# A change to a kernel

A Trainium2 kernel in raw Bass. Each change is traced through the code before it is run; then its result is given, and at the end why.

## The inputs

From the reference program:

~~~python
D_MODEL = 1024
BATCH = 1
SEQ = 256
DEPTH = 1
DEC_BATCH = 8
DEC_SEQ = 4
PAST_LEN = 1024
PAGE_SIZE = 128
MIX_W = D_MODEL
POOL_W = MIX_W // 2
POOL_WINDOWS = (2, 4, 8, 16)
N_POOL_GROUPS = 4
POOL_GW = POOL_W // N_POOL_GROUPS
POOL_STATE = 15
ATT_W = MIX_W - POOL_W
HEAD_DIM = 128
N_HEADS = ATT_W // HEAD_DIM
IDX_HEADS = 8
IDX_DIM = 64
TOPK_MAX = 256
ROPE_THETA = 10000.0
Q_BLOCK = 128
N_KEYS = 128
N_EXPERTS = N_KEYS * N_KEYS
PEER_HEADS = 8
PEER_TOPK = 16
PEER_QDIM = 256
PEER_HALF = PEER_QDIM // 2
PEER_BLOCK = 128
EPS = 1e-6
SPLIT_SIZES = (POOL_W, N_HEADS * HEAD_DIM, HEAD_DIM, HEAD_DIM, IDX_HEADS * IDX_DIM, IDX_DIM, IDX_HEADS)
IN_W = POOL_W + N_HEADS * HEAD_DIM + 2 * HEAD_DIM + IDX_HEADS * IDX_DIM + IDX_DIM + IDX_HEADS
kernel_name = "hybrid_pool_dsa_peer_step"
_drawn_inputs = setup_inputs
def setup_inputs(seed: int = 0) -> dict:
    key = jax.random.key(seed)
    ks = jax.random.split(key, 24)
    f32 = jnp.float32
    n_pages = PAST_LEN // PAGE_SIZE
    n_used = DEC_BATCH * n_pages
    n_pool = (n_used * 5 + 3) // 4
    nrm = lambda k, shape, s: jax.random.normal(k, shape, f32) * s
    perm = jax.random.permutation(ks[0], n_pool)[:n_used]
    return {
        "x_prompt": nrm(ks[1], (BATCH, SEQ, D_MODEL), 1.0),
        "x_sample": nrm(ks[2], (DEC_BATCH, DEC_SEQ, D_MODEL), 1.0),
        "cache_k": nrm(ks[3], (DEPTH, n_pool, PAGE_SIZE, HEAD_DIM), 1.0),
        "cache_v": nrm(ks[4], (DEPTH, n_pool, PAGE_SIZE, HEAD_DIM), 1.0),
        "cache_ik": nrm(ks[5], (DEPTH, n_pool, PAGE_SIZE, IDX_DIM), 1.0),
        "state_pool": nrm(ks[6], (DEPTH, DEC_BATCH, POOL_STATE, POOL_W), 1.0),
        "page_table": perm.reshape(DEC_BATCH, n_pages).astype(jnp.int32),
        "norm1_g": 1.0 + nrm(ks[7], (DEPTH, D_MODEL), 0.02),
        "w_in": nrm(ks[8], (DEPTH, D_MODEL, IN_W), D_MODEL ** -0.5),
        "q_norm_g": 1.0 + nrm(ks[9], (DEPTH, HEAD_DIM), 0.02),
        "k_norm_g": 1.0 + nrm(ks[10], (DEPTH, HEAD_DIM), 0.02),
        "w_pool": nrm(ks[11], (DEPTH, N_POOL_GROUPS, POOL_GW, POOL_GW), POOL_GW ** -0.5),
        "pool_scale": 1.0 + nrm(ks[12], (DEPTH, POOL_W), 0.1),
        "w_o": nrm(ks[13], (DEPTH, MIX_W, D_MODEL), MIX_W ** -0.5),
        "norm2_g": 1.0 + nrm(ks[14], (DEPTH, D_MODEL), 0.02),
        "w_pq": nrm(ks[15], (DEPTH, D_MODEL, PEER_HEADS * PEER_QDIM), D_MODEL ** -0.5),
        "sub_keys": nrm(ks[16], (DEPTH, PEER_HEADS, 2, N_KEYS, PEER_HALF), PEER_HALF ** -0.5),
        "expert_u": nrm(ks[17], (DEPTH, N_EXPERTS, D_MODEL), D_MODEL ** -0.5),
        "expert_v": nrm(ks[18], (DEPTH, N_EXPERTS, D_MODEL), 0.35),
    }
def setup_inputs(seed=0):
    import zlib
    import numpy as np
    out = dict(_drawn_inputs(seed))
    spreads = {}
    factors = {'q_norm_g': 5.968, 'norm2_g': 2.8}
    for name, (base, spread) in spreads.items():
        noise = np.random.default_rng([zlib.crc32(name.encode()), seed]).standard_normal(out[name].shape)
        drawn = base * np.exp(spread * noise) if base else spread * noise
        out[name] = __import__('jax').numpy.asarray(drawn.astype(out[name].dtype))
    for name, factor in factors.items():
        out[name] = (out[name] * factor).astype(out[name].dtype)
    return out
~~~

## The kernel

This version passes the check below. Parts that the changes do not touch are left out, as marked.

~~~python
from contextlib import ExitStack
import numpy as np
import concourse.bass as bass
from concourse import mybir
ALU = mybir.AluOpType
ACT = mybir.ActivationFunctionType
AX = mybir.AxisListType.X
F32 = mybir.dt.float32
F32R = mybir.dt.float32r
BF16 = mybir.dt.bfloat16
I32 = mybir.dt.int32
U32 = mybir.dt.uint32
P = 128
# ... lines 14 to 19 left out
def shape_constants(SEQ, DB, DS, PAST, NH, HD, IH, ID, NST):
    NT = SEQ + DB * DS
# ... lines 22 to 24 left out
        half = dim // 2
# ... lines 26 to 58 left out
    return dict(c_rope=rope, c_band=band, c_band_state=band_state, c_band_new=band_new, c_causal=causal,
                c_causal_new=causal_new, c_fold=fold, c_own=own, c_ident=np.eye(P, dtype=np.float32), c_iota=iota)
class Named(dict):
    def __init__(self, nc, ctx):
        self.nc, self.ctx = nc, ctx
    def __missing__(self, name):
# ... lines 65 to 71 stand in the diff
    DB, NPG = page_table.shape
    SEQ = k_prompt.shape[2]
    DS = k_sample.shape[2]
    D = x_t.shape[0] * x_t.shape[1]
# ... lines 76 to 82 left out
    NK = keys_t.shape[2]
# ... lines 84 to 88 left out
    KC = D // P
    NS = DB * DS
    NT = SEQ + NS
# ... lines 92 to 105 left out
    ctx = ExitStack()
    psum = ctx.enter_context(nc.psum_tensor("psum", [P, 8, BANK], F32))
# ... lines 108 to 110 left out
    def at(name, off, shape, dt=F32):
        n = int(np.prod(shape[1:])) * (2 if dt == BF16 else 4)
        assert off * 4 + n <= WORDS * 4, (name, off, n, WORDS)
        high[0] = max(high[0], off * 4 + n)
        return nc.alloc_sbuf_tensor_at(name, shape, dt, offset=base + off * 4)
    cur = [0]
    def take(name, shape, dt=F32):
        n = (int(np.prod(shape[1:])) * (2 if dt == BF16 else 4) + 31) // 32 * 8
        t = at(name, cur[0], shape, dt)
        cur[0] += n
        return t
    ident = take("ident", [P, P])
    iota16 = take("iota16", [P, P], BF16)
    gains = take("gains", [P, 2 * KC + NG])
    NU = NK
    iT = take("iT", [P, NT])
    jT = take("jT", [P, NT])
# ... lines 128 to 133 stand in the diff
    w_o_sb = at("w_o_sb", F0, [P, 8, 2, 4, P])
# ... lines 135 to 139 left out
    cur[0] = W0
# ... lines 141 to 155 left out
    cur[0] = W0 + DB * NPG * HD
# ... lines 157 to 159 left out
    diag1 = at("diag1", cur[0] + EARLY * KC * P, [P, IH, P])
    w_slice = take("w_slice", [P, SLICES, KC, P])
    rwork = at("rwork", cur[0], [P, 2, 4, NK])
# ... lines 163 to 168 stand in the diff
    assert cur[0] <= Z0
    cur[0] = Z0
# ... lines 171 to 175 left out
    sq2 = at("sq2", A1, [P, KC, NT])
    h2 = take("h2", [P, KC, NT])
    xT = take("xT", [P, KC, NT])
# ... lines 179 to 181 left out
    cur[0] = F0 + NK * NT
# ... lines 183 to 193 left out
    cur[0] = F0 + NK * NT + 8 * D
# ... lines 195 to 200 left out
    rstd_a = take("rstd_a", [P, NT])
    rstd_b = take("rstd_b", [P, NT])
# ... lines 203 to 206 left out
    cur[0] = F0 + NK * NT + 10 * D
# ... lines 208 to 214 left out
    cur[0] = F0 + NK * NT + 10 * D + 2 * KC * NT
# ... lines 216 to 222 left out
    cur[0] = T0
# ... lines 224 to 228 left out
    cur[0] = Z0 + 2 * RSLOTS * NK
# ... lines 230 to 233 left out
    cur[0] = D0
    si = take("si", [P, 3, RSLOTS, TK], U32)
    fi = take("fi", [P, 3, RH, TK], U32)
    q_tr = take("q_tr", [P, 2, P])
# ... lines 238 to 255 stand in the diff
    sum_ps = psum[:, 0, 3 * P + 3 * RH:3 * P + 6 * RH].rearrange("p (t h) -> p t h", t=3)
    sib_ps = psum[:, 1, 0:RSLOTS * TK].rearrange("p (r a) -> p r a", a=TK)
# ... lines 258 to 265 stand in the diff
        shape = list(a.shape)
        shape[axis] = n
        return a.to_broadcast(shape)
    FRONT = 16
# ... lines 270 to 276 left out
    EXP_AT = 28
# ... lines 278 to 286 stand in the diff
    early_loads = [
        (rope[0:NS, 2, :], c_rope[SEQ:NT, :]), (rope[:, 0:2, :], c_rope[0:SEQ, :].rearrange("(t p) c -> p t c", p=P)),
# ... lines 289 to 298 left out
    def page_loads(eng, first, cache, dst, width, sem, pages_n):
        with eng.Fori(0, pages_n // 4) as i:
            pg = [eng.value_load(pages[0:1, bass.ds(4 * i + (first + u), 1)], min_val=0, max_val=NPOOL - 1)
                  for u in range(4)]
            for u in range(4):
                eng.dma_start(dst[:, bass.ds((4 * i + (first + u)) * width, width)],
                              cache[0, bass.ds(pg[u], 1), :, :].rearrange("a p d -> (a p) d")).then_inc(sem, 16)
# ... lines 306 to 312 stand in the diff
            a = copy(sr[:, t, 4 * q4:4 * q4 + 4, :].rearrange("p a b -> p (a b)"), psum[:, 4 + t, :])
        a.then_inc(S["rs_copied"], 1)
    with nc.Block() as block:
        @block.sync
        def _(sp):
            for k in range(0, KC, 2):
                sp.dma_start(xT[:, k:k + 2, :], x_t[:, k:k + 2, :]).then_inc(S[f"x_in{k // 2}"], 16)
            sp.dma_start(ident[:], c_ident).then_inc(S["ident_in"], 16)
            for k in range(KC):
                sp.dma_start(w_most[:, k], w_in_blocks[k, :, 0:3, :]).then_inc(S[f"w_in_in{k}"], 16)
# ... lines 323 to 384 left out
            def load_u(row, slot):
                sp.dma_start(w_raw[:, slot], expert_ut[bass.ds(row, 1)].rearrange("a p c j -> p (a c) j")
                             ).then_inc(w_in_ring[slot], 16)
            def load_v(row, slot):
                sp.dma_start(w_raw[:, slot].rearrange("p c j -> p (c j)"),
                             v_rows[bass.ds(row, 1)].rearrange("a p d -> (a p) d")).then_inc(w_in_ring[slot], 16)
# ... lines 391 to 395 left out
            for n in range(FRONT):
                sp.wait_ge(S["prod_done"], n + 1)
                load_u(n + RING, n % RING)
                if n % 3 == 1 and n < 9:
# ... lines 400 to 420 stand in the diff
                n = in_.shape[0]
                return pe.transpose(out, in_, ident[0:n, 0:n])
# ... lines 423 to 426 left out
            mm.then_inc(S["ssq_done"], 1)
# ... lines 428 to 440 left out
            for k in range(KC):
                pe.wait_ge(S["hT_ready"], k + 1)
                pe.wait_ge(S[f"w_in_in{k}"], 32)
                for j in range(4):
                    mm = pe.matmul(psum[32 * j:32 * j + 32, 0, 0:ZQ], hT[:, k, SEQ:NT],
                                   w_cols(j, k), start=(k == 0), stop=(k == KC - 1),
                                   tile_position=(0, 32 * j), skip_group_check=True)
# ... lines 448 to 608 left out
            for i, c in enumerate(CHUNKS):
# ... lines 610 to 613 left out
                for k in range(4):
                    mm = pe.matmul(wo_bank(c), w_slice[:, i // 2].rearrange("p (a k) j -> p a k j", a=2)[:, i % 2, k, :],
                                   catT[:, 4 + k, 0:SEQ], start=False, stop=(k == 3), skip_group_check=True)
                mm.then_inc(S["wo_psum"], 1)
# ... lines 618 to 624 stand in the diff
                scores_s(g, q_s, lambda b: kT[:, b, :], lambda b: qkT[:, NH, SEQ + b * DS:SEQ + (b + 1) * DS],
# ... lines 626 to 666 left out
            def sample_values(g):
                pe.wait_ge(S["v_in"], 16 * DB * NPG)
                pe.wait_ge(S["sT_copied"], g + 1)
                for n in range(-1, NPG):
                    for j in range(4):
# ... lines 672 to 674 left out
                        mm = pe.matmul(psum[rows, 6 + g, 0:HD], a, b, start=(n < 0), stop=(n == NPG - 1),
                                       tile_position=(0, 32 * j), skip_group_check=True)
# ... lines 677 to 681 left out
            def sample_wo():
                pe.wait_ge(S["w_o_in"], 16 * KC)
                pe.wait_ge(S["ys_copied"], 2)
                for k in range(KC):
                    for j in range(4):
                        mm = pe.matmul(psum[32 * j:32 * j + 32, 6, 0:2 * P], catT[:, k, SEQ:NT],
                                       w_o_sb[:, 4 * (k // 4) + j, :, k % 4, :], start=(k == 0), stop=(k == KC - 1),
                                       tile_position=(0, 32 * j), skip_group_check=True)
                mm.then_inc(S["wo_s_psum"], 1)
            def sample_wo_t():
                pe.wait_ge(S["wo_rows_copied"], 1)
                for a in range(2):
# ... lines 694 to 703 stand in the diff
            for r in range(1, 11):
# ... lines 705 to 727 left out
            rq(15)
# ... lines 729 to 734 stand in the diff
                    pe.wait_ge(S["rq_s_copied"], i)
                for k in range(KC):
                    for j in range(4):
                        mm = pe.matmul(psum[32 * j:32 * j + 32, 6, 0:P], h2[:, k, SEQ:NT], w_slice[:, j, k, :],
                                       start=(k == 0), stop=(k == KC - 1), tile_position=(0, 32 * j),
                                       skip_group_check=True)
                mm.then_inc(S["rq_s_psum"], 1)
            def rq_s_t(i):
# ... lines 743 to 745 left out
                tr(psum[:, 7, 0:P], q_rows[:, i % 2, :]).then_inc(S["q_tr_psum"], 1)
            def rs_s(i):
                pe.wait_ge(S["q_tr_copied"], i + 1)
                for j in range(4):
                    mm = pe.matmul(psum[32 * i:32 * i + 32, 0, j * NK:(j + 1) * NK],
# ... lines 751 to 765 stand in the diff
            def spread(s, k, free=True):
                pe.wait_ge(S["hot_ready"], k + 1)
                if free:
                    pe.wait_ge(S["g_done"], k - 1)
                for b in range(NB):
                    mm = pe.matmul(psum[:, 6 + s % 2, b * NU:(b + 1) * NU], j_hot[:, s % 2, b, :],
# ... lines 772 to 778 stand in the diff
                prod_u(n % RING, n, n >= RING)
                if n < 12 and n % 3 == 1:
                    rq_s(n // 3)
                if n < 12 and n % 3 == 2:
# ... lines 783 to 788 stand in the diff
            for t in range(3):
# ... lines 790 to 802 left out
            with pe.Fori(G_AT // RING + 1, G_END // RING) as m:
# ... lines 804 to 837 stand in the diff
                return act.activation(out, in_, ACT.Copy)
            for c in range(KC):
                act.wait_ge(S[f"x_in{c // 2}"], 16)
                act.activation(sq[:, c, :], xT[:, c, :], ACT.Square).then_inc(S["sq_ready"], 1)
            act.wait_ge(S["rstd_half"], 1)
            act.activation(rstd_a[:, :], rstd_b[:, :], ACT.Sqrt).then_inc(S["rstd_root"], 1)
# ... lines 844 to 904 left out
            def prompt_exp(t):
# ... lines 906 to 909 left out
                for h in range(NH):
                    src = psum[:, 2, h * K:(h + 1) * K] if t == 0 else psum[:, h // 2, (h % 2) * K:(h % 2 + 1) * K]
                    a = act.activation(prob_p[:, h, 0:K], src,
                                       ACT.Exp, bias=small[:, 28 + 24 * t + h:29 + 24 * t + h], scale=SC,
                                       accum_out=small[:, 32 + 24 * t + h:33 + 24 * t + h])
# ... lines 915 to 936 left out
# ... lines 937 to 944 stand in the diff
                copy(log_s[:, g, 0:PAST], psum[:, big:big + 2, :].rearrange("p a b -> p (a b)"))
                copy(log_s[:, g, PAST:KEYS], psum[:, few, 0:DS]).then_inc(S["log_s_copied"], 1)
            def split_w(s, q, n, free=True):
                act.wait_ge(w_in_ring[s], 16 * q)
                if free:
                    act.wait_ge(S["prod_done"], n - 3)
                copy(w_hi[:, s], w_raw[:, s]).then_inc(S["w_hi_ready"], 1)
# ... lines 952 to 956 left out
            def sample_exp(g):
                act.wait_ge(S["s_max"], g + 1)
                act.activation(log_s[:, g, :], log_s[:, g, :], ACT.Exp, bias=small[:, 42 + g:43 + g], scale=SC,
                               accum_out=small[:, 44 + g:45 + g]).then_inc(S["s_exp"], 1)
            def copy_sT(g):
# ... lines 962 to 964 left out
                copy(pnewT[:, g, :], psum[0:NS, 6 + g, P:2 * P]).then_inc(S["sT_copied"], 1)
            copy_log(0)
            copy_log(1)
# ... lines 968 to 974 stand in the diff
            act.wait_ge(S["rows_out"], 16 * (9 + 1 + DB))
            rs_copy(act, copy, 0)
# ... lines 977 to 988 left out
            for g in range(2):
                act.wait_ge(S["ys_psum"], g + 1)
                copy(ys_rows[:, g, :], psum[:, 6 + g, 0:HD]).then_inc(S["ys_rows_copied"], 1)
# ... lines 992 to 998 left out
# ... lines 999 to 1011 stand in the diff
            split_w(2, 1, 2, False)
            def next_w(s, m, n, free=True):
                split_w((s + 3) % RING, m + (1 if s == 0 else 2), n + 3, free)
# ... lines 1015 to 1029 stand in the diff
                ahead(n // RING, n % RING, n > 0)
                if n < 12 and n % 3 == 1:
# ... lines 1032 to 1035 left out
                    copy(q_rows[:, i % 2, :], psum[:, 6, 0:P]).then_inc(S["rq_s_copied"], 1)
                if n < 12 and n % 3 == 2:
                    i = n // 3
                    act.wait_ge(S["q_tr_psum"], i + 1)
# ... lines 1040 to 1047 stand in the diff
                    ahead(m, s)
# ... lines 1049 to 1076 left out
            def high_ag(s, v, free=True):
                if free:
                    act.wait_ge(S["prod_done"], v + (NU - 3))
                copy(ag_hi[:, s, :], store[:, bass.ds(v, 1)].rearrange("p a t -> p (a t)")
                     ).then_inc(S["ag_hi_ready"], 1)
            for s in range(RING):
                gated(NU // RING - 1, s)
                if s >= 2:
# ... lines 1085 to 1103 stand in the diff
            def settle(ins):
                steps[0] += 1
                ins.then_inc(S["pool_step"], 1)
                pool.wait_ge(S["pool_step"], steps[0])
# ... lines 1108 to 1156 left out
            v_loads(0, V_FIRST)
# ... lines 1158 to 1179 stand in the diff
            def settle(ins):
                steps[0] += 1
                ins.then_inc(S["dve_step"], 1)
                dve.wait_ge(S["dve_step"], steps[0])
            def inverse_mean(out, in_, n, half):
                settle(dve.tensor_scalar(out, in_, 1.0 / n, EPS, ALU.mult, ALU.add))
                dve.reciprocal(out, out).then_inc(half, 1)
            dve.wait_ge(S["ssq_done"], 1)
# ... lines 1188 to 1260 left out
            def add_wo(i):
                c = CHUNKS[i]
                dve.wait_ge(S["wo_psum"], i + 1)
                dve.tensor_tensor(xT[:, c, 0:SEQ], xT[:, c, 0:SEQ], psum[:, 4 + c // 2, (c % 2) * SEQ:(c % 2 + 1) * SEQ],
                                  ALU.add).then_inc(S["x1_prompt"], 1)
            dve.tensor_copy(fold16[:], fold[:])
# ... lines 1267 to 1276 stand in the diff
            between = {1: ((rope_qk, 2),),
# ... lines 1278 to 1297 left out
            for g in range(2):
# ... lines 1299 to 1301 left out
                dve.tensor_tensor(pnew[:, g, :].rearrange("p (b s) -> p b s", b=DB), bc(own[:, g, :], 2, DS),
                                  bc(log_s[:, g, PAST:KEYS], 1, DB), ALU.mult).then_inc(S["pnew_ready"], 1)
            dve.wait_ge(S["wo_sT_psum"], 1)
            x_s = xT[:, :, SEQ:NT].rearrange("p (b a g) t -> p a b g t", a=2, g=2)
            for a in range(2):
# ... lines 1307 to 1315 stand in the diff
            def best16(tiles, values, places, left, sources):
# ... lines 1317 to 1330 left out
            def route(tiles, h0, blocks):
# ... lines 1332 to 1336 left out
                for t in tiles:
                    for i, h in enumerate(two):
                        ins = dve.tensor_tensor(cand[:, slot[t], i], bc(sv[:, t, 2 * h], 2, TK),
# ... lines 1340 to 1371 left out
            for t in range(3):
# ... lines 1373 to 1383 left out
                settle(dve.tensor_reduce(sum_ps[:, t, 0:H], slots[:, t, 2, 0:H], AX, ALU.add))
                settle(dve.reciprocal(sum_ps[:, t, 0:H], sum_ps[:, t, 0:H]))
# ... lines 1386 to 1391 stand in the diff
                    dve.wait_ge(S["hot_ready"], k)
# ... lines 1393 to 1396 left out
                dve.tensor_tensor(j_hot[:, k % 2], bc(iota_ps, 1, NB), bc(jT[:, token], 2, P), ALU.is_equal)
# ... lines 1398 to 1404 stand in the diff
                dve.tensor_tensor(row, psum[:, 2 + s, 0:done], row, ALU.mult).then_inc(S["act_free"], 1)
            def weigh(k):
                n = G_AT + k
# ... lines 1408 to 1418 stand in the diff
                if k + 1 < G_STEPS:
                    hots(k + 1)
# ... lines 1421 to 1453 stand in the diff
    nc = bacc.Bacc("TRN2", target_bir_lowering=False, num_devices=1)
    a = {n: np.ascontiguousarray(inputs[n]) for n in _INS}
    SEQ, D = inputs["x_prompt"].shape[1:]
    DB, DS, _ = inputs["x_sample"].shape
# ... lines 1458 to 1463 left out
    KC = D // P
# ... lines 1465 to 1497 left out
~~~

## The check

Each version is built for the chip and then run in the instruction-level simulator with its race detector on. The run must end, and the outputs must be finite and agree with the reference within bounds. A version can fail by a data race, a semaphore race, a deadlock, NaN or inf, wrong values, a read of memory that it has not written, or a refusal by the build. The simulator fills memory that was never written with NaN and refuses most reads of bytes that still belong to an earlier tile.

## Change 1, to the kernel above

~~~diff
--- before.py
+++ after.py
@@ -65,7 +65,7 @@
         self[name] = self.ctx.enter_context(self.nc.semaphore(name))
         return self[name]
 def hybrid_kernel(nc, x_t, cache_kt, cache_v, cache_ikt, state_pool, page_table, gain_cols, head_gains,
-                  w_in_blocks, w_pool, w_o_half, w_pq_cols, keys_t, expert_ut, expert_v, c_rope, c_band, c_band_state, c_band_new, c_causal, c_causal_new,
+                  w_in_blocks, w_pool, w_o_half, w_pq_cols, keys_t, expert_ut, expert_u, expert_v, c_rope, c_band, c_band_state, c_band_new, c_causal, c_causal_new,
                   c_fold, c_own, c_ident, c_iota,
                   y_t, k_prompt, v_prompt, ik_prompt, pool_prompt,
                   k_sample, v_sample, ik_sample, pool_sample):
@@ -128,6 +128,9 @@
     wT = take("wT", [P, NT])
     small = take("small", [P, 64])
     top8 = take("top8", [P, 8])
+    eidx = take("eidx", [P, NS], U32)
+    dots = take("dots", [P, NS])
+    a_s = take("a_s", [P, NS])
     F0 = cur[0]
     kT = take("kT", [P, DB, PAST])
     ikT = at("ikT", F0, [ID, DB, PAST])
@@ -163,6 +166,7 @@
     probT_s = at("probT_s", cur[0], [P, NPG, P])
     prob_p = take("prob_p", [P, NH, SEQ])
     sr_s = at("sr_s", cur[0], [P, 4, NK])
+    h_rows = at("h_rows", cur[0], [NS, D])
     probT = take("probT", [P, NPG, P])
     ys_rows = take("ys_rows", [P, 2, HD])
     wo_rows = take("wo_rows", [P, 2, P])
@@ -238,18 +242,26 @@
     assert cur[0] <= F0 + NK * NT
     cur[0] = F0
     RING = 4
-    store = take("store", [P, NU, NT])
+    store = take("store", [P, NU, SEQ])
+    rows_in = take("rows_in", [P, 4, D])
+    assert cur[0] == F0 + NK * NT
     w_raw = at("w_raw", cur[0], [P, RING, KC, P])
     w_lo = take("w_lo", [P, RING, KC, P], F32R)
     w_hi = take("w_hi", [P, RING, KC, P], F32R)
     NB = 4
-    ag_hi = at("ag_hi", cur[0], [P, RING, NT], F32R)
-    ag_lo = at("ag_lo", cur[0] + RING * NT, [P, 2, NT], F32R)
+    ag_hi = at("ag_hi", cur[0], [P, RING, SEQ], F32R)
+    ag_lo = at("ag_lo", cur[0] + RING * SEQ, [P, 2, SEQ], F32R)
     j_hot = take("j_hot", [P, 2, NB, P])
     i_hot = take("i_hot", [P, 2, NB, NU])
-    x_res = at("x_res", cur[0], [P, KC, NT])
-    h_hi = take("h_hi", [P, KC, NT], F32R)
-    h_lo = take("h_lo", [P, KC, NT], F32R)
+    H0 = cur[0]
+    h_hi = take("h_hi", [P, KC, SEQ], F32R)
+    h_lo = take("h_lo", [P, KC, SEQ], F32R)
+    cur[0] = H0
+    x_res = take("x_res", [P, KC, NT])
+    a_diag = take("a_diag", [P, NS, NS])
+    eye = take("eye", [P, NS, NS], BF16)
+    y_rows = take("y_rows", [P, 2, P])
+    assert cur[0] <= H0 + 2 * KC * SEQ
     iota_ps = psum[:, 0, 0:P]
     fab_ps = psum[:, 0, P:P + 2 * RH * TK].rearrange("p (c n) -> p c n", c=2)
     top_ps = psum[:, 0, 3 * P:3 * P + 3 * RH].rearrange("p (t h) -> p t h", t=3)
@@ -258,8 +270,11 @@
     fab_int = psum[:, 1, RSLOTS * TK:RSLOTS * TK + 2 * RH * TK].bitcast(U32).rearrange("p (c n) -> p c n", c=2)
     eq_ps = psum[:, 1, :].rearrange("p (b i) -> p b i", b=NB)
     x1_save = nc.dram_tensor("x1_save", [P, KC, NT], F32, kind="Internal").ap()
+    h_save = nc.dram_tensor("h_save", [NS, D], F32, kind="Internal").ap()
     S = Named(nc, ctx)
     w_slice_in = [ctx.enter_context(nc.semaphore(f"w_slice_in{i}")) for i in range(SLICES)]
+    h_wide_in = [ctx.enter_context(nc.semaphore(f"h_wide_in{i}")) for i in range(2)]
+    row_in = [ctx.enter_context(nc.semaphore(f"row_in{i}")) for i in range(4)]
     w_in_ring = [ctx.enter_context(nc.semaphore(f"w_in_ring{i}")) for i in range(RING)]
     def bc(ap, axis, n):
         a = ap.unsqueeze(axis)
@@ -278,9 +293,16 @@
     SLOT_BANKS = (7, 6, 1)
     SLOTS_AT = 36
     G_AT = 44
-    G_STEPS = NT // NB
+    G_STEPS = SEQ // NB
     G_END = G_AT + G_STEPS
     LAST = 2 * NU
+    LO_FROM = G_END + RING
+    DOT_AT = tuple(G_AT + 2 + 3 * u for u in range(NS))
+    ROW_AT = tuple(NU + 18 + 13 * u // 4 for u in range(NS))
+    U_FETCH = tuple(n - 1 for n in DOT_AT)
+    V_FETCH = tuple(max(n - 9, DOT_AT[-1] + 4 + u) for u, n in enumerate(ROW_AT))
+    GELU_AT = DOT_AT[-1] + 3
+    DIAG_AT = GELU_AT + 2
     assert G_AT % RING == 0 and G_END % RING == 0 and G_END <= NU - RING
     v_rows = expert_v.rearrange("a (n p) d -> (a n) p d", p=P)
     gain_loads = [(pages[0:1, :], page_table.rearrange("b n -> (b n)").unsqueeze(0)), (gains[:, :], gain_cols)]
@@ -306,7 +328,15 @@
     def ik_loads(eng, first, n, sem="ik_in"):
         page_loads(eng, first, cache_ikt, ikT[:].rearrange("p b k -> p (b k)"), PAGE, S[sem], n)
     def weighed(k):
-        return min(NB * (k + 1), NT)
+        return min(NB * (k + 1), SEQ)
+    def y_bank(c):
+        return psum[:, (6, 6, 7, 7, 0, 1, 4, 5)[c], (c % 2 if c < 4 else 0) * SEQ:(c % 2 + 1 if c < 4 else 1) * SEQ]
+    def low_by_dve(n):
+        return n >= LO_FROM and n % RING == RING - 1
+    def low_count(n):
+        if low_by_dve(n):
+            return (n - LO_FROM) // RING + 1
+        return n + 1 - max(0, n - LO_FROM) // RING
     def rs_copy(act, copy, q4):
         act.wait_ge(S["rs_psum"], 4 * q4 + 4)
         for t in range(2):
@@ -400,21 +430,38 @@
                     q = Q_SAMPLE + SLICES * (n // 3 + 1)
                     for i in range(SLICES):
                         load_slice(q + i)
+                if n == 8:
+                    sp.wait_ge(S["rows_copied"], 2)
+                    sp.dma_start(h_save, h_rows[:]).then_inc(S["h_saved"], 16)
                 if n == 11:
                     sp.dma_start(x1_save, xT[:]).then_inc(S["x1_saved"], 16)
-            with sp.Fori(FRONT // RING + 1, NU // RING) as m:
+            with sp.Fori(FRONT // RING + 1, G_AT // RING) as m:
                 for s in range(RING):
                     sp.wait_ge(S["prod_done"], RING * m + (s - RING + 1))
                     load_u(RING * m + s, s)
-            with sp.Fori(0, NU // RING) as m:
-                for s in range(RING):
-                    sp.wait_ge(S["prod_done"], RING * m + (NU + s - RING + 1))
-                    load_v(RING * m + s, s)
-            sp.dma_start(x_res[:], x1_save).then_inc(S["x_res_in"], 16)
+            def load_h(u):
+                if u == 0:
+                    sp.wait_ge(S["eidx_ready"], 1)
+                if u >= 2:
+                    sp.wait_ge(S["dots_done"], u - 1)
+                sp.dma_start(rows_in[:, 2 + u % 2, :], h_save[u:u + 1, :].to_broadcast([P, D])
+                             ).then_inc(h_wide_in[u % 2], 16)
+            for n in range(G_AT, LAST):
+                sp.wait_ge(S["prod_done"], n - RING + 1)
+                if n < NU:
+                    load_u(n, n % RING)
+                else:
+                    load_v(n - NU, n % RING)
+                if n in DOT_AT:
+                    load_h(DOT_AT.index(n))
+                if n == NU + 2 * RING:
+                    sp.dma_start(x_res[:], x1_save).then_inc(S["x_res_in"], 16)
+            sp.wait_ge(S["y_added"], 1)
+            sp.dma_start(y_t[:, :, SEQ:NT], x_res[:, :, SEQ:NT]).then_inc(S["out_done"], 16)
             for c in range(0, KC, 2):
-                sp.wait_ge(S["y_added"], c + 2)
-                sp.dma_start(y_t[:, c:c + 2, :], x_res[:, c:c + 2, :]).then_inc(S["out_done"], 16)
-            sp.wait_ge(S["out_done"], 16 * (1 + KC // 2))
+                sp.wait_ge(S["y_added"], c + 3)
+                sp.dma_start(y_t[:, c:c + 2, 0:SEQ], x_res[:, c:c + 2, 0:SEQ]).then_inc(S["out_done"], 16)
+            sp.wait_ge(S["out_done"], 16 * (2 + KC // 2))
         @block.tensor
         def _(pe):
             def tr(out, in_):
@@ -618,7 +665,7 @@
             for i, c in enumerate(CHUNKS):
                 pe.wait_ge(S["sq2_ready"], i + 1)
                 mm = pe.matmul(psum[:, 0, 0:SEQ], ones[:, :], sq2[:, c, 0:SEQ], start=(i == 0), stop=(i == KC - 1))
-            mm.then_inc(S["ssq2_done"], 1)
+            mm.then_inc(S["ssq_done"], 1)
             def sample_logits(g):
                 pe.wait_ge(S["k_in"], 16 * K_SP)
                 pe.wait_ge(S["k_in_pool"], 16 * K_POOL)
@@ -694,10 +741,10 @@
                     mm = tr(psum[:, 7, a * P:(a + 1) * P], wo_rows[:, a, :])
                 mm.then_inc(S["wo_sT_psum"], 1)
             def sample_ssq():
-                pe.wait_ge(S["sq2_s_ready"], 1)
+                pe.wait_ge(S["sq2_ready"], KC + 1)
                 for c in range(KC):
                     mm = pe.matmul(psum[:, 2, 0:NS], ones[:, :], sq2[:, c, SEQ:NT], start=(c == 0), stop=(c == KC - 1))
-                mm.then_inc(S["ssq2_s_done"], 1)
+                mm.then_inc(S["ssq_done"], 1)
             sample_logits(0)
             sample_logits(1)
             rq(0)
@@ -729,6 +776,8 @@
             rs(14)
             rs(15)
             def rq_s(i):
+                if i == 0:
+                    pe.wait_ge(S["h2_s_ready"], 1)
                 for j in range(4):
                     slice_in(KC + RSLOTS + 4 * i + j)
                 if i:
@@ -751,15 +800,27 @@
                                    q_tr[:, i % 2, 32 * j:32 * j + 32], keysT[:, 4 * i + j, :], start=True, stop=True,
                                    skip_group_check=True, tile_position=(0, 32 * i))
                 mm.then_inc(S["rs_s_psum"], 1)
-            def prod_u(s, n, free=True):
+            def h_turn(half):
+                pe.wait_ge(S["h2_s_ready"], 1)
+                if half:
+                    pe.wait_ge(S["rows_copied"], 1)
+                for c in range(4):
+                    mm = tr(psum[0:NS, 1, c * P:(c + 1) * P], h2[:, 4 * half + c, SEQ:NT])
+                mm.then_inc(S["rows_turned"], 1)
+            def low_in(n):
+                pe.wait_ge(S["w_lo_dve" if low_by_dve(n) else "w_lo_ready"], low_count(n))
+            def prod_u(s, n, free=True, late=False):
                 pe.wait_ge(S["w_hi_ready"], n + 1)
-                pe.wait_ge(S["w_lo_ready"], n + 1)
+                if late:
+                    low_in(n)
+                else:
+                    pe.wait_ge(S["w_lo_ready"], n + 1)
                 if free:
                     pe.wait_ge(S["act_free"], n - 3)
                 i = 0
                 for c in range(KC):
                     for a, b in ((w_hi, h_hi), (w_hi, h_lo), (w_lo, h_hi)):
-                        mm = pe.matmul(psum[:, 2 + s, 0:NT], a[:, s, c, :], b[:, c, :],
+                        mm = pe.matmul(psum[:, 2 + s, 0:SEQ], a[:, s, c, :], b[:, c, :],
                                        start=(i == 0), stop=(i == 3 * KC - 1))
                         i += 1
                 mm.then_inc(S["prod_done"], 1)
@@ -772,7 +833,6 @@
                                    i_hot[:, s % 2, b, :], start=True, stop=True, skip_group_check=True)
                 mm.then_inc(S["g_psum"], 1)
             pe.wait_ge(S["h_lo_p"], 1)
-            pe.wait_ge(S["h_lo_s"], 1)
             for n in range(FRONT):
                 if n == 2:
                     pe.wait_ge(S["rs_copied"], 4)
@@ -783,6 +843,8 @@
                     rq_s_t(n // 3)
                 if 3 <= n < 13 and n % 3 == 0:
                     rs_s(n // 3 - 1)
+                if n in (3, 6):
+                    h_turn(n // 3 - 1)
             with pe.Fori(FRONT // RING, SLOTS_AT // RING) as m:
                 for s in range(RING):
                     prod_u(s, RING * m + s)
@@ -804,34 +866,46 @@
                 for s in range(RING):
                     prod_u(s, RING * m + s)
                     spread(s, RING * m + (s - G_AT))
-            with pe.Fori(G_END // RING, NU // RING) as m:
-                for s in range(RING):
-                    prod_u(s, RING * m + s)
-            def prod_v(s, v, first=False, last=False):
-                pe.wait_ge(S["w_hi_ready"], v + (NU + 1))
-                pe.wait_ge(S["w_lo_ready"], v + (NU + 1))
+            for n in range(G_END, NU):
+                prod_u(n % RING, n, late=True)
+            def prod_v(v, first=False, last=False):
+                s = v % RING
+                pe.wait_ge(S["w_hi_ready"], NU + v + 1)
+                low_in(NU + v)
                 pe.wait_ge(S["ag_hi_ready"], v + 1)
                 pe.wait_ge(S["ag_lo_ready"], v + 1)
+                if first:
+                    pe.wait_ge(S["g_done"], G_STEPS)
                 for c in range(KC):
-                    if first and c == 0:
-                        pe.wait_ge(S["g_done"], G_STEPS)
-                    if first and c >= 4:
+                    if first and c >= 6:
                         pe.wait_ge(S["act_free"], NU + (c - 7))
                     i = 0
                     for a, b in ((w_hi, ag_hi[:, s, :]), (w_hi, ag_lo[:, s % 2, :]), (w_lo, ag_hi[:, s, :])):
-                        mm = pe.matmul(psum[:, (c + 6) % 8, 0:NT], a[:, s, c, :], b, start=(first and i == 0), stop=(last and i == 2), skip_group_check=True)
+                        mm = pe.matmul(y_bank(c), a[:, s, c, :], b, start=(first and i == 0 and c not in (1, 3)),
+                                       stop=(last and i == 2), skip_group_check=True)
                         i += 1
                     if last:
                         mm.then_inc(S["y_psum"], 1)
                 if not last:
                     mm.then_inc(S["prod_done"], 1)
-            for s in range(RING):
-                prod_v(s, s, first=(s == 0))
-            with pe.Fori(1, NU // RING - 1) as m:
-                for s in range(RING):
-                    prod_v(s, RING * m + s)
-            for s in range(RING):
-                prod_v(s, NU - RING + s, last=(s == RING - 1))
+            def expert_rows(u):
+                if u == 0:
+                    pe.wait_ge(S["diag_a_ready"], 1)
+                pe.wait_ge(row_in[u % 4], 16 * ((NS // 2 if u % 4 < 2 else 0) + u // 4 + 1))
+                for j in range(4):
+                    mm = pe.matmul(psum[32 * j:32 * j + 32, 2, 0:2 * P], a_diag[:, u, :],
+                                   rows_in[:, u % 4, j * 2 * P:(j + 1) * 2 * P], start=(u == 0), stop=(u == NS - 1),
+                                   tile_position=(0, 32 * j), skip_group_check=True)
+                mm.then_inc(S["rows_done"], 1)
+            for v in range(NU):
+                if NU + v in ROW_AT:
+                    expert_rows(ROW_AT.index(NU + v))
+                if v == NU - 4:
+                    pe.wait_ge(S["rows_copied"], 3)
+                    for a in range(2):
+                        mm = tr(psum[:, 3, a * P:(a + 1) * P], y_rows[:, a, :])
+                    mm.then_inc(S["rows_turned"], 1)
+                prod_v(v, first=(v == 0), last=(v == NU - 1))
         @block.scalar
         def _(act):
             def copy(out, in_):
@@ -937,8 +1011,8 @@
             for i, c in enumerate(CHUNKS):
                 act.wait_ge(S["x1_prompt"], i + 1)
                 act.activation(sq2[:, c, 0:SEQ], xT[:, c, 0:SEQ], ACT.Square).then_inc(S["sq2_ready"], 1)
-            act.wait_ge(S["rstd2_half"], 1)
-            act.activation(rstd_a[:, 0:SEQ], rstd_b[:, 0:SEQ], ACT.Sqrt).then_inc(S["rstd2_root"], 1)
+            act.wait_ge(S["rstd_half"], 2)
+            act.activation(rstd_a[:, 0:SEQ], rstd_b[:, 0:SEQ], ACT.Sqrt).then_inc(S["rstd_root"], 1)
             def copy_log(g):
                 act.wait_ge(S["log_g_done"], g + 1)
                 big, few = ((2, 1), (6, 5))[g]
@@ -968,7 +1042,7 @@
             copy_q(0)
             copy_q(1)
             act.wait_ge(S["h2_ready"], KC)
-            copy(h_hi[:, :, 0:SEQ], h2[:, :, 0:SEQ]).then_inc(S["h_hi_p"], 1)
+            copy(h_hi[:], h2[:, :, 0:SEQ]).then_inc(S["h_hi_p"], 1)
             copy_q(2)
             copy_q(3)
             copy_q(4)
@@ -999,13 +1073,11 @@
             act.wait_ge(S["wo_s_psum"], 1)
             copy(wo_rows[:].rearrange("p a b -> p (a b)"), psum[:, 6, 0:2 * P]).then_inc(S["wo_rows_copied"], 1)
             act.wait_ge(S["x1_ready"], 1)
-            act.activation(sq2[:, :, SEQ:NT], xT[:, :, SEQ:NT], ACT.Square).then_inc(S["sq2_s_ready"], 1)
+            act.activation(sq2[:, :, SEQ:NT], xT[:, :, SEQ:NT], ACT.Square).then_inc(S["sq2_ready"], 1)
             copy_q(14)
             split_w(0, 1, 0, False)
-            act.wait_ge(S["rstd2_s_half"], 1)
-            act.activation(rstd_a[:, SEQ:NT], rstd_b[:, SEQ:NT], ACT.Sqrt).then_inc(S["rstd2_s_root"], 1)
-            act.wait_ge(S["h2_s_ready"], 1)
-            copy(h_hi[:, :, SEQ:NT], h2[:, :, SEQ:NT]).then_inc(S["h_hi_s"], 1)
+            act.wait_ge(S["rstd_half"], 3)
+            act.activation(rstd_a[:, SEQ:NT], rstd_b[:, SEQ:NT], ACT.Sqrt).then_inc(S["rstd_root"], 1)
             copy_q(15)
             split_w(1, 1, 1, False)
             rs_copy(act, copy, 3)
@@ -1015,15 +1087,15 @@
             def ahead(m, s, free=True):
                 n = RING * m + s
                 act.wait_ge(S["prod_done"], n + 1)
-                act.activation(store[:, bass.ds(n, 1)].rearrange("p a t -> p (a t)"), psum[:, 2 + s, 0:NT], ACT.Gelu
+                act.activation(store[:, bass.ds(n, 1)].rearrange("p a t -> p (a t)"), psum[:, 2 + s, 0:SEQ], ACT.Gelu
                                ).then_inc(S["act_free"], 1)
                 next_w(s, m, n, free)
-            def gated(m, s, done=NT):
+            def gated(m, s, done=SEQ):
                 n = RING * m + s
                 act.wait_ge(S["prod_done"], n + 1)
                 a = act.activation(psum[:, 2 + s, 0:done], psum[:, 2 + s, 0:done], ACT.Gelu)
-                if done < NT:
-                    a = act.activation(store[:, n, done:NT], psum[:, 2 + s, done:NT], ACT.Gelu)
+                if done < SEQ:
+                    a = act.activation(store[:, n, done:SEQ], psum[:, 2 + s, done:SEQ], ACT.Gelu)
                 a.then_inc(S["act_ready"], 1)
                 next_w(s, m, n)
             for n in range(FRONT):
@@ -1040,8 +1112,13 @@
                     if i >= 2:
                         act.wait_ge(S["rs_s_psum"], i - 1)
                     copy(q_tr[:, i % 2, :], psum[:, 7, 0:P]).then_inc(S["q_tr_copied"], 1)
+                if n in (3, 6):
+                    half = n // 3 - 1
+                    act.wait_ge(S["rows_turned"], half + 1)
+                    copy(h_rows[:, 4 * P * half:4 * P * (half + 1)], psum[0:NS, 1, :]).then_inc(S["rows_copied"], 1)
                 if n == 13:
                     act.wait_ge(S["rs_s_psum"], 4)
+                    act.wait_ge(S["h_saved"], 16)
                     copy(sr_s[:].rearrange("p a b -> p (a b)"), psum[:, 0, :]).then_inc(S["sr_s_copied"], 1)
             with act.Fori(FRONT // RING, EXP_AT // RING) as m:
                 for s in range(RING):
@@ -1085,19 +1162,17 @@
                     act.wait_ge(S["g_done"], G_STEPS)
                     high_ag(s - 2, s - 2, False)
             act.wait_ge(S["act_free"], NU)
-            for s in range(RING):
-                high_ag((s + 2) % RING, s + 2, s >= 2)
-                next_w(s, NU // RING, NU + s)
-            with act.Fori(1, NU // RING - 1) as m:
-                for s in range(RING):
-                    high_ag((s + 2) % RING, RING * m + (s + 2))
-                    next_w(s, m + NU // RING, RING * m + (NU + s))
-            m = NU // RING - 1
-            for s in range(RING):
-                if s < 2:
-                    high_ag((s + 2) % RING, RING * m + s + 2)
-                if s < 1:
-                    next_w(s, m + NU // RING, RING * m + NU + s)
+            for v in range(NU):
+                if v + 2 < NU:
+                    high_ag((v + 2) % RING, v + 2, v >= 2)
+                if v + 3 < NU:
+                    next_w(v % RING, (NU + v) // RING, NU + v)
+                if NU + v == GELU_AT:
+                    act.wait_ge(S["dots_done"], NS)
+                    act.activation(a_s[:, :], dots[:, :], ACT.Gelu).then_inc(S["a_s_ready"], 1)
+                if NU + v == ROW_AT[-1] + 2:
+                    act.wait_ge(S["rows_done"], NS)
+                    copy(y_rows[:].rearrange("p a b -> p (a b)"), psum[:, 2, 0:2 * P]).then_inc(S["rows_copied"], 1)
         @block.gpsimd
         def _(pool):
             steps = [0]
@@ -1158,22 +1233,42 @@
             pool.wait_ge(S["log_p_psum"], 2)
             v_loads(V_FIRST, DB * NPG - V_FIRST)
             pool.wait_ge(S["h_hi_p"], 1)
-            pool.tensor_tensor(h_lo[:, :, 0:SEQ], h2[:, :, 0:SEQ], h_hi[:, :, 0:SEQ].bitcast(F32), ALU.subtract
-                               ).then_inc(S["h_lo_p"], 1)
+            pool.wait_ge(S["pnew_ready"], 2)
+            pool.tensor_tensor(h_lo[:], h2[:, :, 0:SEQ], h_hi[:].bitcast(F32), ALU.subtract).then_inc(S["h_lo_p"], 1)
             def low_w(s, n):
                 pool.wait_ge(S["w_hi_ready"], n + 1)
                 pool.tensor_tensor(w_lo[:, s], w_raw[:, s], w_hi[:, s].bitcast(F32), ALU.subtract
                                    ).then_inc(S["w_lo_ready"], 1)
-            low_w(0, 0)
-            pool.wait_ge(S["h_hi_s"], 1)
-            pool.tensor_tensor(h_lo[:, :, SEQ:NT], h2[:, :, SEQ:NT], h_hi[:, :, SEQ:NT].bitcast(F32), ALU.subtract
-                               ).then_inc(S["h_lo_s"], 1)
-            low_w(1, 1)
-            low_w(2, 2)
-            low_w(3, 3)
-            with pool.Fori(1, LAST // RING) as m:
+            for n in range(RING):
+                low_w(n, n)
+            with pool.Fori(1, G_AT // RING) as m:
                 for s in range(RING):
                     low_w(s, RING * m + s)
+            u_table = expert_u.rearrange("a n d -> (a n) d")
+            v_table = expert_v.rearrange("a n d -> (a n) d")
+            def fetch_u(u):
+                if u == 0:
+                    pool.wait_ge(S["eidx_ready"], 1)
+                if u >= 2:
+                    pool.wait_ge(S["dots_done"], u - 1)
+                pool.indirect_dma_start(rows_in[:, u % 2, :], None, u_table,
+                                        bass.IndirectOffsetOnAxis(ap=eidx[:, u:u + 1], axis=0)
+                                        ).then_inc(row_in[u % 2], 16)
+            def fetch_v(u):
+                if u < 4:
+                    pool.wait_ge(S["dots_done"], NS)
+                else:
+                    pool.wait_ge(S["rows_done"], u - 3)
+                pool.indirect_dma_start(rows_in[:, u % 4, :], None, v_table,
+                                        bass.IndirectOffsetOnAxis(ap=eidx[:, u:u + 1], axis=0)
+                                        ).then_inc(row_in[u % 4], 16)
+            for n in range(G_AT, LAST):
+                if not low_by_dve(n):
+                    low_w(n % RING, n)
+                if n in U_FETCH:
+                    fetch_u(U_FETCH.index(n))
+                if n in V_FETCH:
+                    fetch_v(V_FETCH.index(n))
         @block.vector
         def _(dve):
             steps = [0]
@@ -1267,10 +1362,10 @@
             dve.wait_ge(S["score_s_copied"], 1)
             settle(dve.tensor_tensor(score_s[:, PAST:KEYS], score_s[:, PAST:KEYS], causal_new[:, :], ALU.add))
             def norm2_p(_):
-                dve.wait_ge(S["ssq2_done"], 1)
-                inverse_mean(rstd_b[:, 0:SEQ], psum[:, 0, 0:SEQ], D, S["rstd2_half"])
+                dve.wait_ge(S["ssq_done"], 2)
+                inverse_mean(rstd_b[:, 0:SEQ], psum[:, 0, 0:SEQ], D, S["rstd_half"])
             def h2_p(_):
-                dve.wait_ge(S["rstd2_root"], 1)
+                dve.wait_ge(S["rstd_root"], 2)
                 for c in range(KC):
                     dve.scalar_tensor_tensor(h2[:, c, 0:SEQ], xT[:, c, 0:SEQ], gains[:, KC + c:KC + c + 1],
                                              rstd_a[:, 0:SEQ], ALU.mult, ALU.mult).then_inc(S["h2_ready"], 1)
@@ -1307,9 +1402,9 @@
                 ins = dve.tensor_tensor(x_s[:, a], x_s[:, a], psum[:, 7, a * P:(a + 1) * P].rearrange(
                     "p (g b t) -> p b g t", g=2, b=2), ALU.add)
             ins.then_inc(S["x1_ready"], 1)
-            dve.wait_ge(S["ssq2_s_done"], 1)
-            inverse_mean(rstd_b[:, SEQ:NT], psum[:, 2, 0:NS], D, S["rstd2_s_half"])
-            dve.wait_ge(S["rstd2_s_root"], 1)
+            dve.wait_ge(S["ssq_done"], 3)
+            inverse_mean(rstd_b[:, SEQ:NT], psum[:, 2, 0:NS], D, S["rstd_half"])
+            dve.wait_ge(S["rstd_root"], 3)
             settle(dve.tensor_tensor(h2[:, :, SEQ:NT], xT[:, :, SEQ:NT], bc(rstd_a[:, SEQ:NT], 1, KC), ALU.mult))
             dve.tensor_tensor(h2[:, :, SEQ:NT], h2[:, :, SEQ:NT], bc(gains[:, KC:2 * KC], 2, NS), ALU.mult
                               ).then_inc(S["h2_s_ready"], 1)
@@ -1386,6 +1481,9 @@
                 dve.tensor_tensor(slots[:, t, 2, 0:H], slots[:, t, 2, 0:H], bc(sum_ps[:, t, 0:H], 2, TK), ALU.mult
                                   ).then_inc(S["slots_ready"], 1)
             dve.wait_ge(S["slots_copied"], 3)
+            dve.wait_ge(S["x1_saved"], 16)
+            dve.scalar_tensor_tensor(eidx[:, :], iT[:, SEQ:NT], float(NK), jT[:, SEQ:NT], ALU.mult, ALU.add
+                                     ).then_inc(S["eidx_ready"], 1)
             def hots(k):
                 token = slice(NB * k, NB * (k + 1))
                 if k:
@@ -1398,7 +1496,7 @@
                 dve.wait_ge(S["eq_ready"], k + 1)
                 dve.tensor_tensor(i_hot[:, k % 2], eq_ps, bc(wT[:, token], 2, NU), ALU.mult
                                   ).then_inc(S["hot_ready"], 1)
-            def gate(s, n, steps, done=NT):
+            def gate(s, n, steps, done=SEQ):
                 dve.wait_ge(S["act_ready"], n - (G_AT - 1))
                 dve.wait_ge(S["g_done"], steps)
                 row = store[:, bass.ds(n, 1)].rearrange("p a t -> p (a t)")[:, 0:done]
@@ -1408,11 +1506,26 @@
                 dve.wait_ge(S["g_psum"], k + 1)
                 if k == 0:
                     dve.wait_ge(S["act_free"], n)
-                    dve.wait_ge(S["x1_saved"], 16)
                 g = psum[:, 6 + k % 2, :].rearrange("p (b i) -> p i b", i=NU)
                 part = store[:, :, NB * k:NB * (k + 1)]
                 dve.tensor_copy(part[:, n:NU], g[:, n:NU])
                 dve.tensor_tensor(part[:, 0:n], g[:, 0:n], part[:, 0:n], ALU.mult).then_inc(S["g_done"], 1)
+            def dot(u):
+                dve.wait_ge(row_in[u % 2], 16 * (u // 2 + 1))
+                dve.wait_ge(h_wide_in[u % 2], 16 * (u // 2 + 1))
+                dve.scalar_tensor_tensor(rows_in[:, u % 2, :], rows_in[:, u % 2, :], 1.0, rows_in[:, 2 + u % 2, :],
+                                         ALU.mult, ALU.mult, accum_out=dots[:, u:u + 1]).then_inc(S["dots_done"], 1)
+            def low_w(n):
+                s = n % RING
+                dve.wait_ge(S["w_hi_ready"], n + 1)
+                dve.tensor_tensor(w_lo[:, s], w_raw[:, s], w_hi[:, s].bitcast(F32), ALU.subtract
+                                  ).then_inc(S["w_lo_dve"], 1)
+            def low_ag(v, free=True):
+                dve.wait_ge(S["ag_hi_ready"], v + 1)
+                if free:
+                    dve.wait_ge(S["prod_done"], v + (NU - 1))
+                dve.tensor_tensor(ag_lo[:, v % 2, :], store[:, v, :], ag_hi[:, v % RING, :].bitcast(F32), ALU.subtract
+                                  ).then_inc(S["ag_lo_ready"], 1)
             hots(0)
             for k in range(G_STEPS):
                 n = G_AT + k
@@ -1421,33 +1534,43 @@
                 if k:
                     gate((n - 1) % RING, n - 1, k, weighed(k - 1))
                 weigh(k)
-            gate(RING - 1, G_END - 1, G_STEPS)
-            with dve.Fori(G_END // RING, NU // RING - 1) as m:
-                for s in range(RING):
-                    gate(s, RING * m + s, G_STEPS)
-            def low_ag(s, v, free=True):
-                dve.wait_ge(S["ag_hi_ready"], v + 1)
-                if free:
-                    dve.wait_ge(S["prod_done"], v + (NU - 1))
-                dve.tensor_tensor(ag_lo[:, s % 2, :],
-                                  store[:, bass.ds(v, 1)].rearrange("p a t -> p (a t)"),
-                                  ag_hi[:, s, :].bitcast(F32), ALU.subtract).then_inc(S["ag_lo_ready"], 1)
-            for s in range(RING):
-                gate(s, NU - RING + s, G_STEPS)
-                if s >= 2:
-                    low_ag(s - 2, s - 2, False)
-            for s in range(2, RING):
-                low_ag(s, s)
-            with dve.Fori(1, NU // RING) as m:
-                for s in range(RING):
-                    low_ag(s, RING * m + s)
-            dve.wait_ge(S["x_res_in"], 16)
+                if n in DOT_AT:
+                    dot(DOT_AT.index(n))
+            for n in range(G_END - 1, NU):
+                gate(n % RING, n, G_STEPS)
+                if n >= G_END and n in DOT_AT:
+                    dot(DOT_AT.index(n))
+                if low_by_dve(n + 3) and n + 3 < NU:
+                    low_w(n + 3)
+                if n >= NU - 2:
+                    low_ag(n - (NU - 2), False)
+            low_w(NU + 3)
+            for v in range(2, NU):
+                low_ag(v)
+                if v == 2:
+                    settle(dve.tensor_tensor(eye[:], bc(iota16[:, 0:NS], 1, NS), bc(iota16[:, 0:NS], 2, NS),
+                                             ALU.is_equal))
+                if NU + v in DOT_AT:
+                    dot(DOT_AT.index(NU + v))
+                if NU + v == DIAG_AT:
+                    dve.wait_ge(S["a_s_ready"], 1)
+                    settle(dve.tensor_tensor(a_s[:, :], a_s[:, :], wT[:, SEQ:NT], ALU.mult))
+                    dve.tensor_tensor(a_diag[:], eye[:], bc(a_s[:, :], 2, NS), ALU.mult
+                                      ).then_inc(S["diag_a_ready"], 1)
+                if low_by_dve(NU + v + 2) and v + 2 < NU:
+                    low_w(NU + v + 2)
+                if v == NU - 2:
+                    dve.wait_ge(S["x_res_in"], 16)
+                    dve.wait_ge(S["rows_turned"], 3)
+                    x_s = x_res[:, :, SEQ:NT].rearrange("p (j a) t -> p a j t", a=2)
+                    dve.tensor_tensor(x_s, x_s, psum[:, 3, 0:2 * P].rearrange("p (a j t) -> p a j t", a=2, t=NS),
+                                      ALU.add).then_inc(S["y_added"], 1)
             for c in range(KC):
-                dve.wait_ge(S["y_psum"], c + 1)
-                dve.tensor_tensor(x_res[:, c, :], x_res[:, c, :], psum[:, (c + 6) % 8, 0:NT], ALU.add
+                dve.wait_ge(S["y_psum"], (2, 2, 4, 4, 5, 6, 7, 8)[c])
+                dve.tensor_tensor(x_res[:, c, 0:SEQ], x_res[:, c, 0:SEQ], y_bank(c), ALU.add
                                   ).then_inc(S["y_added"], 1)
     ctx.close()
-_INS = ["cache_v", "state_pool", "page_table", "w_pool", "expert_v"]
+_INS = ["cache_v", "state_pool", "page_table", "w_pool", "expert_u", "expert_v"]
 def kernel(**inputs):
     import concourse.bacc as bacc
     from concourse.bass_utils import run_bass_kernel_spmd
~~~

### Trace

1. Hunks in order.
 - Signature and `_INS` gain `expert_u`.
 - `eidx`, `dots`, `a_s` (96 words) are added before `F0`.
 - `h_rows` is aliased with `sr_s` and `probT`.
 - `store` shrinks to 256 tokens, and `rows_in` takes the freed words.
 - `ag_*` and `h_hi`/`h_lo` shrink; `x_res`, `a_diag`, `eye`, `y_rows` share the h area.
 - `h_save`, `h_wide_in`, `row_in` and schedule tuples appear; `G_STEPS` is 64.
 - SP: unrolled loads, `load_h`, `h_save`, split output.
 - PE: `ssq_done` merged, `h_lo_s` wait dropped, `h_turn` (bank 1), `y_bank`, `expert_rows` (bank 2), a late transpose (bank 3).
 - ACT: `h_rows` copy, a late Gelu, `y_rows`.
 - Pool: row gathers, fewer `low_w`.
 - DVE: `eidx`, `dot`, `low_w`, `a_diag`, sample add.

2. Numbers. NT=288, NS=32, NU=128, `G_END`=108, `LO_FROM`=112, `LAST`=256. `DOT_AT` is 46..139 by 3; `ROW_AT` is 146..246; `U_FETCH` is 45..138. `V_FETCH` starts 143,144,145,146,150 and ends at 237, with no repeat. `GELU_AT`=142, `DIAG_AT`=144.

3. Space. `store` is 128·256=32768 words and `rows_in` 4096, so the sum is 36864=NK·NT, as asserted. `x_res` 2304 + `a_diag` 1024 + `eye` 512 (bf16) + `y_rows` 256 = 4096 = 2·KC·SEQ. `h_rows` needs 1024 words and `probT` reserves 1024. The 384-byte growth before `F0` cannot be set against the unseen total.

4. Merged semaphores. Is `ssq_done` ambiguous? All three increments come from PE, `rstd_half` from DVE, `rstd_root` from ACT, each in program order; the waits ask 1, 2, 3. `sq2_ready` reaches KC+1 only from ACT. They are unambiguous.

5. Removed `h_lo_s` wait. `sample_ssq` writes bank 2 and DVE reads it; `prod_u(0)` also writes bank 2 with `free` false. Previously `h_lo_s` implied `h2_s_ready`. `split_w(0)` precedes `act.wait_ge(S["rstd_half"], 3)`, so it gives no order. However, PE issues `rs(15)` before the front loop, and that consumes the q that `copy_q(15)` copies after the `rstd_half` 3 wait. That wait follows DVE's settled read of bank 2. The body of `rs` is not printed, but it must have its copied q. Removed order on `h2`: `rq_s(0)` now has `pe.wait_ge(S["h2_s_ready"], 1)`, as does `h_turn`.

6. `h_turn`. At n=3 and n=6 it writes bank 1, partitions 0–31, four [32,128] transposes. PE at n=2 waited for `rs_copied` 4, which ACT issues after `copy_q(15)`, so router queries in any bank are drained. Could DVE's `sib_ps` in bank 1 collide? The printed part does not show where `route` starts. `fab_ps` and `top_ps` share bank 0 with `rs_s`, which PE writes until n=12, so bank-0 routing must already wait for `sr_s_copied`, which follows both row copies. Whether bank 1 is touched earlier is in omitted lines.

7. `h_rows`. ACT copies at n=3 and n=6, each after `rows_turned`; PE's second half waits `rows_copied` 1. SP saves after `rows_copied` 2. `sr_s` overlaps, and ACT waits `h_saved` 16 before writing it. `load_h` reads `h_save` after `eidx_ready`, which follows `sr_s_copied` and therefore `h_saved`.

8. h area. `h_hi` now fills words that formerly were sample gaps. A small buffer might have lived there; the new `pool.wait_ge(S["pnew_ready"], 2)` holds `h_lo` back until `pnew_ready` is 2. `x_res` is loaded at n=136 after `prod_done` 133, beyond all 128 `prod_u`. `eye` is written after `low_ag(2)`, which waits `prod_done` 129. Both uses follow the last read of `h_hi`/`h_lo`.

9. Row gathers. Before `eidx`, DVE waits `slots_copied` 3 and `x1_saved` 16, so xT and routing data are finished before `rows_in` is written. `fetch_u(u)` waits `dots_done` u-1, i.e. `dot(u-2)`; so does `load_h`. Each semaphore has one DMA in flight: `dot(0)` waits 16, `dot(2)` 32, `dot(30)` 256 on `row_in[0]`. `fetch_v(0..3)` wait 32 dots; later ones wait `rows_done` u-3, freeing slot u-4. `expert_rows(0)` waits 16·17, matching 16 U fetches plus one; slot 2 waits 16. The Trainium skill's DMA page warns that two DMAs sharing a semaphore can satisfy a wait early; this schedule keeps them serial.

10. Deadlock among fetch and compute? For u=2, Pool at n=51 has done `low_w(51)` before waiting for `dot(0)` at DVE step 46, which needs PE only near 46. SP at n=52 has issued `load_u(52)` before `load_h(2)`. For u=31, Pool 138 waits `dot(29)` at DVE v=5; weights to 138 are already split. At the end, ACT v=14 waits 32 dots, DVE supplies the last at v=11, DVE's v=16 waits `a_s_ready`, and PE's v=18 waits `diag_a_ready`. The order goes forward.

11. Low halves. DVE takes 115,119,...,255; loop n=112 gives 115, n=124 gives 127, then 131 is explicit, then v=5 gives 135 and v=125 gives 255. `low_count(115)`=1, (119)=2. Pool's count for 116 is 117-1=116 and for 120 is 121-2=119, equal to its actual increments. `low_w(131)` needs `split_w(131)`, which ACT issues at v=0 after `act_free` 128; all gates precede it. Every slot reuse is behind `split_w`'s `prod_done` n-3.

12. Dots placement. The k loop covers 46..106 (21 dots), the next loop 109..127 (7), the v loop 130..139 (4): 32 in all.

13. `y_bank`. Chunks 0/1 share bank 6 and 2/3 bank 7. `start` is set for c=0 and withheld for c=1. The PSUM page states that `first_mm` clears the bank's bits over the written quadrants, so c=1's first matmul overwrites. Banks 6, 7, 0, 1 are free after `g_done` 64; bank 4 needs `act_free` 127 and bank 5 needs 128, and the waits give exactly those. Final DVE reads wait y_psum 2,2,4,4,5..8, so no half-bank read meets a write.

14. Sample output. Rows 32j+t, columns a·128+p hold d=256j+128a+p, so chunk 2j+a; `x_s` uses `(j a)`, consistent. Bank 2 is free by step 13. ACT at v=120 waits 32 rows, PE v=124 transposes into bank 3, and DVE v=126 adds after `rows_turned` 3. SP's `y_added` 1 and c+3 match the DVE order; `out_done` reaches 16·6. The sample columns and 0:SEQ are disjoint.

15. Values. `eidx`=iT·128+jT is below 2^24, and `a_diag[:,u,t]` is gated Gelu times identity, so one token's row receives one u. `dot` sums through `accum_out`; the reduction of `scalar_tensor_tensor` there is builder behaviour that the Trainium skill does not say, though a sum is the plain reading.

16. Weighing. No failure follows from printed lines. The riskiest new access is `h_turn` on bank 1, ordered behind `rs_copied` 4 with routing placement unseen; next is bank 2 after the dropped wait, closed by ACT's `rstd_half` 3 wait ahead of `copy_q(15)`. The forecast is that the version passes, with a data race as the likeliest alternative.

Verdict before the run: it passes the check (chance of passing: 76 in 100).

### Result

The version passed the check.

## Why change 1 passed

A near version failed with a data race:

~~~text
PsumBankConflict: PSUM bank conflict (core 0): DVE READ(psum) and the earlier PE WRITE(psum) both use PSUM bank 6, partitions 0-31, and nothing orders them: the earlier instruction is PE instruction #7337 and engine DVE is only synchronized with PE instructions through #7334.
Prior Instruction I-7803 :  PE Matmult out=[dt.float32@psum_set+3328:[[4096, 128], [1, 256]]] in=[dt.float32r@ag_hi_145_set+768:[[1024, 128], [1, 256]], dt.float32r@w_lo_143_set+3200:[[4096, 128], [1, 128]]] start_tensor_calc=False stop_tensor_calc=True tile_size=(128, 128) tile_position=(0, 0)  update:S[y_psum]++1
[cut]
~~~

From that version to this one:

~~~diff
--- before.py
+++ after.py
@@ -330,4 +330,6 @@
     def weighed(k):
         return min(NB * (k + 1), SEQ)
+    def y_bank(c):
+        return psum[:, (6, 6, 7, 7, 0, 1, 4, 5)[c], (c % 2 if c < 4 else 0) * SEQ:(c % 2 + 1 if c < 4 else 1) * SEQ]
     def low_by_dve(n):
         return n >= LO_FROM and n % RING == RING - 1
@@ -867,6 +869,4 @@
             for n in range(G_END, NU):
                 prod_u(n % RING, n, late=True)
-            def y_bank(c):
-                return psum[:, (6, 7, 0, 1)[c // 2], (c % 2) * SEQ:(c % 2 + 1) * SEQ]
             def prod_v(v, first=False, last=False):
                 s = v % RING
@@ -878,7 +878,9 @@
                     pe.wait_ge(S["g_done"], G_STEPS)
                 for c in range(KC):
+                    if first and c >= 6:
+                        pe.wait_ge(S["act_free"], NU + (c - 7))
                     i = 0
                     for a, b in ((w_hi, ag_hi[:, s, :]), (w_hi, ag_lo[:, s % 2, :]), (w_lo, ag_hi[:, s, :])):
-                        mm = pe.matmul(y_bank(c), a[:, s, c, :], b, start=(first and i == 0 and c % 2 == 0),
+                        mm = pe.matmul(y_bank(c), a[:, s, c, :], b, start=(first and i == 0 and c not in (1, 3)),
                                        stop=(last and i == 2), skip_group_check=True)
                         i += 1
@@ -1565,7 +1567,6 @@
                                       ALU.add).then_inc(S["y_added"], 1)
             for c in range(KC):
-                dve.wait_ge(S["y_psum"], c + 1)
-                dve.tensor_tensor(x_res[:, c, 0:SEQ], x_res[:, c, 0:SEQ],
-                                  psum[:, (6, 7, 0, 1)[c // 2], (c % 2) * SEQ:(c % 2 + 1) * SEQ], ALU.add
+                dve.wait_ge(S["y_psum"], (2, 2, 4, 4, 5, 6, 7, 8)[c])
+                dve.tensor_tensor(x_res[:, c, 0:SEQ], x_res[:, c, 0:SEQ], y_bank(c), ALU.add
                                   ).then_inc(S["y_added"], 1)
     ctx.close()
~~~

The place most easily broken is the final evacuation, where PE is still writing the last chunks while DVE adds the first. Chunks 0 and 1 share bank 6, chunks 2 and 3 share bank 7. The line that keeps it right is `dve.wait_ge(S["y_psum"], (2, 2, 4, 4, 5, 6, 7, 8)[c])`: DVE reads chunk 0 only after chunk 1 has finished.

The near version paired all eight chunks as `(6, 7, 0, 1)[c // 2]` and waited `c + 1`. Its message names the PE write at `psum_set+3328`, which is 6·512+256, so chunk 1 in bank 6. DVE was ordered only through #7334, and the write is #7337: exactly one chunk of three matmuls later. The DVE read is therefore likely chunk 0's. Different columns do not help; the rule, from the message and the PSUM page, is by bank and partitions.

Chunks 4 to 7 now own banks 0, 1, 4, 5, so waits 5 to 8 suffice. Banks 4 and 5 bring a new debt to the last gated products, paid by `pe.wait_ge(S["act_free"], NU + (c - 7))`, 127 and 128. Setting `start` only for `c not in (1, 3)` keeps the partner's bits intact.

The trace in hindsight. The forecast was right. Step 13 decided it: it took bank sharing, the 2,2,4,4,5..8 waits and act_free 127 and 128 together. 

Step 16 ranked `h_turn` and bank 2 as riskier than the bank pairs, which the near run shows were the live danger. Step 5 rests on the unprinted bodies of `rs` and `copy_q`; step 6 leaves open whether unprinted routing lines touch bank 1 earlier, and step 7 infers from them that `eidx_ready` comes late enough; step 3 leaves the space total open; step 15 guesses that `accum_out` sums. The pass settles these for the checker only; the chip is not run.

To carry over. When output chunks are repacked two to a PSUM bank, check that the reader's wait covers the last write to the whole bank and not only to its own chunk, or that the later writes to that bank wait for the reader, and that each newly borrowed bank waits for its former reader.
